# Four-branch mixer layer with residual norms and squared-ReLU feed-forward

A Trainium2 kernel in Tile, and a series of changes to it. Each change is traced through the code, then its result is given.

The kernel transposes the 256 × 1024 input once, splits it into a float32r high part and a remainder, and multiplies it by column chunks of `w_in` that are split the same way. Four branches (gated attention with a compressed path, plain attention, a gated convolution and a chunked recurrence) each write their share of `mixh` and `mixl`. The `w_out` matmuls, a layer norm, sixteen feed-forward groups and a second norm follow. PSUM is divided into four tags of two banks, "mm", "tt", "hg" and "acc", and the split weights pass through the pools `raws`, `his` and `los`. Dependencies through tiles order the engines, a tile takes its slot at its first write and gives it up after its last access, and `at_` only sets priorities.

## The inputs

The reference program's inputs, by name, type and shape:

~~~text
x: float32 [1, 256, 1024]
w_in: float32 [1, 1024, 2956]
nsa_cmp_pe: float32 [1, 2, 32, 64]
nsa_cmp_w1: float32 [1, 2, 2048, 256]
nsa_cmp_b1: float32 [1, 2, 256]
nsa_cmp_w2: float32 [1, 2, 256, 64]
conv_dw_w: float32 [1, 31, 256]
conv_dw_b: float32 [1, 256]
conv_ln_g: float32 [1, 256]
conv_ln_b: float32 [1, 256]
conv_pw_w: float32 [1, 256, 256]
hgrn_lb_logits: float32 [1, 256]
hgrn_norm_g: float32 [1, 256]
w_out: float32 [1, 1024, 1024]
ln1_g: float32 [1, 1024]
ln1_b: float32 [1, 1024]
w_ff1: float32 [1, 1024, 4096]
w_ff2: float32 [1, 4096, 1024]
ln2_g: float32 [1, 1024]
ln2_b: float32 [1, 1024]
rel_bias: float32 [8, 32]
~~~

## The kernel

This version passes the check below.

~~~python
from contextlib import ExitStack
import numpy as np
import concourse.bass as bass
import concourse.tile as tile
from concourse import mybir
from concourse._compat import with_exitstack
F32 = mybir.dt.float32
F32R = mybir.dt.float32r
U32 = mybir.dt.uint32
AF = mybir.ActivationFunctionType
ALU = mybir.AluOpType
PSUM = bass.MemoryType.PSUM
DRAM = bass.MemoryType.DRAM
P = 128
S = 256
D = 1024
KT = D // P
D_FF = 4096
NC_CMP = 15
LEVELS = (32, 16, 8, 4, 2, 1)
ALPHA = 2.0 ** 0.25
LN_EPS = 1e-5
RMS_EPS = 1e-6
BIG = 3.0e38
C_ID, C_MEAN, C_BLK, C_HOT, C_LEV = 0, 128, 256, 384, 768
C_END = C_LEV + 64 * len(LEVELS)
R_DW, R_DB, R_CG, R_CB, R_HG, R_G1, R_B1, R_PE, R_BC = 0, 62, 64, 66, 68, 70, 78, 86, 118
R_END = 122
def shape_constants():
    c = np.zeros((P, C_END), np.float32)
    c[:, C_ID:C_ID + P] = np.eye(P)
    c[:, C_MEAN:C_MEAN + P] = 1.0 / 256.0
    for a in (0, 64):
        c[a:a + 64, C_BLK + a:C_BLK + a + 64] = 1.0 / 64.0
    d = np.arange(383) - 127
    n = np.maximum(d, 1)
    large = 16 + (np.log(n / 16.0) / np.log(8.0) * 16 + 1e-9).astype(np.int64)
    bucket = np.where(d < 16, np.maximum(d, 0), np.minimum(large, 31))
    bucket = np.where(d < 0, 32, bucket)
    c[bucket, C_HOT + np.arange(383)] = -1.0
    s = np.arange(P)[:, None]
    for i, b in enumerate(LEVELS):
        up = np.arange(P).reshape(-1, 2, b)[:, 1].reshape(1, -1)
        ok = (s // (2 * b) == up // (2 * b)) & (s % (2 * b) < b)
        c[:, C_LEV + 64 * i:C_LEV + 64 * (i + 1)] = ok
    return c
@with_exitstack
def layer(ctx, tc, I, const, out):
    nc = tc.nc
    V, A, T, G = nc.vector, nc.scalar, nc.tensor, nc.gpsimd
    cst = ctx.enter_context(tc.tile_pool(name="cst", bufs=1))
    raws = ctx.enter_context(tc.tile_pool(name="raws", bufs=5))
    his = ctx.enter_context(tc.tile_pool(name="his", bufs=3))
    los = ctx.enter_context(tc.tile_pool(name="los", bufs=3))
    wk = ctx.enter_context(tc.tile_pool(name="wk", bufs=1))
    dr = ctx.enter_context(tc.tile_pool(name="dr", bufs=1, space=DRAM))
    ps = ctx.enter_context(tc.tile_pool(name="ps", bufs=1, space=PSUM))
    def at_(rank):
        tc.cur_priority = int(rank * 10000)
    BUFS = dict(h=8, c=3, a=6)
    def t2_(tag, name, dt=F32):
        return wk.tile([P, 2, S], dt, name=name, tag=tag, bufs=BUFS[tag])
    def log_sigmoid(dst, z):
        A.activation(dst, z, AF.Abs)
        A.activation(dst, dst, AF.Exp, scale=-1.0)
        A.activation(dst, dst, AF.Ln, bias=1.0)
        V.scalar_tensor_tensor(dst, z, 0.0, dst, op0=ALU.min, op1=ALU.subtract)
    def bank(tag, shape, bufs):
        return ps.tile(shape, F32, name=tag, tag=tag, bufs=bufs)
    def mmbank():
        return bank("mm", [P, 2, S], 2)
    def tbank(shape):
        return bank("tt", shape, 2)
    def hbank(shape):
        return bank("hg", shape, 2)
    def abank(shape):
        return bank("acc", shape, 2)
    x = I["x"][0]
    def load_x(tiles, halves):
        for c in range(0, D, D // halves):
            for t in range(2):
                nc.sync.dma_start(tiles[t][:, c:c + D // halves], x[P * t:P * t + P, c:c + D // halves])
        return tiles
    cc = cst.tile([P, C_END], F32, name="cc")
    xn = load_x([wk.tile([P, D], F32, name="xn", tag="t4", bufs=3) for _ in range(2)], 2)
    nc.scalar.dma_start(cc[:, :C_MEAN], const[:, :C_MEAN])
    relb = cst.tile([8, 32], F32, name="relb")
    nc.scalar.dma_start(relb, I["rel_bias"])
    nc.scalar.dma_start(cc[:33, C_HOT:C_LEV], const[:33, C_HOT:C_LEV])
    A.preload_act_table_set("natural_log_exp_and_others")
    ident = cc[:, C_ID:C_ID + P]
    mean_m = cc[:, C_MEAN:C_MEAN + P]
    blk_m = cc[:, C_BLK:C_BLK + P]
    rows = cst.tile([P, P], F32, name="rows")
    for r0, n, name in ((R_DW, 62, "conv_dw_w"), (R_DB, 2, "conv_dw_b"), (R_CG, 2, "conv_ln_g"),
                        (R_CB, 2, "conv_ln_b"), (R_HG, 2, "hgrn_norm_g"), (R_G1, 8, "ln1_g"),
                        (R_B1, 8, "ln1_b"), (R_PE, 32, "nsa_cmp_pe"), (R_BC, 4, "nsa_cmp_b1")):
        ap = I[name]
        G.dma_start(rows[r0:r0 + n, :], bass.AP(tensor=ap.tensor, offset=ap.offset, ap=[[P, n], [1, P]]))
    G.dma_start(cc[:, C_MEAN:C_HOT], const[:, C_MEAN:C_HOT])
    G.dma_start(cc[:, C_LEV:], const[:, C_LEV:])
    class Weight:
        def __init__(self, rank, shape, pieces, step):
            at_(rank)
            a, b = shape
            self.raw = raws.tile([P, 2048], F32, name="raw")[:, :a * b].rearrange("p (a b) -> p a b", a=a)
            for i, j, k, l, src in pieces:
                nc.sync.dma_start(self.raw[:, i:j, k:l], src)
            self.h = his.tile([P, 2048], F32R, name="hi")[:, :a * b].rearrange("p (a b) -> p a b", a=a)
            self.l = los.tile([P, 2048], F32R, name="lo")[:, :a * b].rearrange("p (a b) -> p a b", a=a)
            for i in range(0, a, step):
                j = min(a, i + step)
                A.activation(self.h[:, i:j], self.raw[:, i:j], AF.Copy)
                V.tensor_tensor(self.l[:, i:j], self.raw[:, i:j], self.h[:, i:j].bitcast(F32), op=ALU.subtract)
    def w_cols(rank, w, *ranges, step=4):
        w = w.rearrange("(k p) n -> p k n", p=P)
        pieces, o = [], 0
        for a, b in ranges:
            pieces += [(k, k + step, o, o + b - a, w[:, k:k + step, a:b]) for k in range(0, KT, step)]
            o += b - a
        return Weight(rank, (KT, o), pieces, step)
    def w_rows(rank, w, r0, n):
        w = w[r0:r0 + n * P, :].rearrange("(k p) n -> p k n", p=P)
        return Weight(rank, (n, w.shape[2]), [(0, n, 0, w.shape[2], w)], 1)
    chunk_no = iter(range(100))
    def in_cols(*ranges, step=4):
        c = next(chunk_no)
        w = w_cols(R_SPLIT + c, I["w_in"][0], *ranges, step=step)
        w.rank = R_PROJ + c
        return w
    R_SPLIT, R_EVAC, R_HGRN, R_CONV, R_CMP, R_NSA, R_MOBA, R_PROJ, R_TAPS, R_WO = (
        100, 150, 200, 210, 215, 220, 230, 300, 400, 500)
    R_NORM, R_ACT, R_FSPLIT, R_FF = 600, 640, 650, 700
    xh = wk.tile([P, KT, S], F32R, name="xh", tag="xh")
    xl = wk.tile([P, KT, S], F32R, name="xl", tag="xl")
    for k in range(0, KT, 2):
        pt = (tbank if k % 4 else hbank)([P, 2, S])
        for i in range(2):
            for t in range(2):
                T.transpose(pt[:, i, P * t:P * t + P], xn[t][:, P * (k + i):P * (k + i) + P], ident)
        A.activation(xh[:, k:k + 2], pt, AF.Copy)
        V.tensor_tensor(xl[:, k:k + 2], pt, xh[:, k:k + 2].bitcast(F32), op=ALU.subtract)
    def proj_t(w, tiles=2):
        at_(w.rank)
        dst = mmbank()
        for i in range(tiles):
            for k in range(KT):
                h, l = w.h[:, k, P * i:P * i + P], w.l[:, k, P * i:P * i + P]
                T.matmul(dst[:, i], h, xh[:, k], start=(k == 0), stop=False)
                T.matmul(dst[:, i], h, xl[:, k], start=False, stop=False)
                T.matmul(dst[:, i], l, xh[:, k], start=False, stop=(k == KT - 1))
        at_(R_EVAC)
        return dst
    def proj_n(w):
        at_(w.rank)
        n = w.h.shape[2]
        dst = mmbank()
        for t in range(2):
            for k in range(KT):
                h, l = xh[:, k, P * t:P * t + P], xl[:, k, P * t:P * t + P]
                T.matmul(dst[:, t, :n], h, w.h[:, k], start=(k == 0), stop=False)
                T.matmul(dst[:, t, :n], h, w.l[:, k], start=False, stop=False)
                T.matmul(dst[:, t, :n], l, w.h[:, k], start=False, stop=(k == KT - 1))
        at_(R_EVAC)
        return dst
    def evac(tag, name, src, scale=1.0):
        dst = t2_(tag, name)
        A.activation(dst, src, AF.Copy, scale=scale)
        return dst
    mixh = wk.tile([P, KT, S], F32R, name="mixh")
    mixl = wk.tile([P, KT, S], F32R, name="mixl")
    def mixed(k, src):
        pairs = [(mixh[:, 2 * k:2 * k + 2], mixl[:, 2 * k:2 * k + 2], src)] if not isinstance(src, list) else [
            (mixh[:, 2 * k + p], mixl[:, 2 * k + p], src[p]) for p in range(2)]
        for h, l, v in pairs:
            A.activation(h, v, AF.Copy)
            V.tensor_tensor(l, v, h.bitcast(F32), op=ALU.subtract)
    flat = lambda t: t.rearrange("p a s -> p (a s)")
    at_(R_HGRN + 2)
    relT = cst.tile([33, 8], F32, name="relT")
    pb = hbank([32, 8])
    T.transpose(pb, relb, ident[:8, :8])
    V.memset(relT[32:33, :], -BIG)
    V.tensor_copy(relT[:32, :], pb)
    pb2 = hbank([8, 384])
    T.matmul(pb2, relT, cc[:33, C_HOT:C_HOT + 384], start=True, stop=True)
    relv = cst.tile([8, 384], F32, name="relv")
    V.tensor_copy(relv, pb2)
    rel_d = dr.tile([8, 384], F32, name="rel_d")
    G.dma_start(rel_d, relv)
    toep = cst.tile([P, 8, S], F32, name="toep", tag="gb", bufs=1)
    G.dma_start(toep, bass.AP(tensor=rel_d.tensor, offset=rel_d.offset, ap=[[1, P], [384, 8], [1, S]]))
    def neg_bias(h0, nh, first, step, n):
        a = toep[:, h0, S - 1 - first:]
        dims = [list(a.ap[0])] + ([[2 * S, nh]] if nh > 1 else []) + [[-step, n]]
        return bass.AP(tensor=a.tensor, offset=a.offset, ap=dims)
    def scores(qT, kT, hb):
        res = []
        for t in range(2):
            n = P * (t + 1)
            pr_ = wk.tile([P, 4, n], F32, name=f"p{t}", tag="t4" if t else "a", bufs=3 if t else BUFS["a"])
            mx = wk.tile([P, 4], F32, name=f"mx{t}", tag=f"mx{t}", bufs=2)
            sm = wk.tile([P, 4], F32, name=f"sm{t}", tag=f"sm{t}", bufs=2)
            for r in range(2):
                pp = tbank([P, 2, n])
                q = slice(64 * r, 64 * r + 64)
                for h in (r, r + 2):
                    T.matmul(pp[:, h // 2], qT[q, h // 2, P * t:P * t + P], kT(h)[q, :n], start=True, stop=True)
                for h in (r, r + 2):
                    V.tensor_tensor_reduce(out=pr_[:, h], in0=pp[:, h // 2], in1=neg_bias(hb + h, 1, S - n, 1, n),
                                           op0=ALU.add, op1=ALU.min, scale=1.0, scalar=BIG, accum_out=mx[:, h:h + 1])
            for h in range(4):
                A.activation(pr_[:, h], pr_[:, h], AF.Exp, scale=-1.0, bias=mx[:, h:h + 1], accum_out=sm[:, h:h + 1])
            res.append((pr_, sm))
        return res
    def weigh(res, g):
        for t in range(2):
            pr_, sm = res[t]
            V.reciprocal(sm, sm)
            if g is not None:
                V.tensor_tensor(sm, sm, gate[:, t, :, g], op=ALU.mult)
            for h in range(4):
                A.activation(pr_[:, h], pr_[:, h], AF.Copy, scale=sm[:, h:h + 1])
    def p_trans(res):
        p0 = wk.tile([P, 4, S], F32, name="pt0", tag="t4", bufs=3)
        p1 = wk.tile([P, 4, P], F32, name="pt1", tag="a", bufs=BUFS["a"])
        for dst, t, s in ((p0[:, :, :P], 0, 0), (p0[:, :, P:], 1, 0), (p1, 1, 1)):
            pt_ = tbank([P, 4, P])
            for h in range(4):
                T.transpose(pt_[:, h], res[t][0][:, h, P * s:P * s + P], ident)
            A.activation(dst, pt_, AF.Copy)
        return p0, p1
    def pv(po, pts, vv, first, last):
        p0, p1 = pts
        for p in range(2):
            for r in range(2):
                h = 2 * p + r
                o = po[p][64 * r:64 * r + 64]
                T.matmul(o, vv(0, h), p0[:, h], start=first, stop=False)
                T.matmul(o[:, P:], vv(1, h), p1[:, h], start=False, stop=last)
    def half_tiles(r):
        return [(t, p, slice(64 * r, 64 * r + 64)) for t in range(2) for p in range(2)]
    qm_w = in_cols((652, 908), step=2)
    km_w = in_cols((908, 1164))
    qm = evac("a", "qm", proj_t(qm_w), -0.125)
    vm_w = in_cols((1164, 1420))
    km = evac("a", "km", proj_t(km_w))
    at_(R_MOBA)
    res = scores(qm, lambda h: km[:, h // 2], 4)
    weigh(res, None)
    pts = p_trans(res)
    vm = evac("a", "vm", proj_n(vm_w))
    at_(R_MOBA + 1)
    pom = [abank([P, S]) for _ in range(2)]
    pv(pom, pts, lambda s, h: vm[:, s, 64 * h:64 * h + 64], True, True)
    mixed(1, pom)
    at_(R_HGRN)
    pr = hbank([P, R_END])
    T.transpose(pr, rows[:R_END, :], ident[:R_END, :R_END])
    cols = cst.tile([P, R_END], F32, name="cols")
    V.tensor_copy(cols, pr)
    eps_rms = cst.tile([P, 1], F32, name="eps_rms")
    G.memset(eps_rms, RMS_EPS)
    eps_ln = cst.tile([P, 1], F32, name="eps_ln")
    G.memset(eps_ln, LN_EPS)
    cg_w = in_cols((1676, 1932))
    ca_w = in_cols((1420, 1676))
    at_(R_CONV)
    hc = wk.tile([P, 2, 30 + S], F32, name="hc")
    G.memset(hc[:, :, :30], 0.0)
    pcg = proj_t(cg_w)
    tg = t2_("c", "tg")
    log_sigmoid(tg, pcg)
    A.activation(tg, tg, AF.Exp)
    pca = proj_t(ca_w)
    V.tensor_tensor(hc[:, :, 30:], tg, pca, op=ALU.mult)
    at_(R_TAPS)
    yc = t2_("c", "yc")
    for k in range(31):
        for i in range(2):
            w = cols[:, R_DW + 2 * k + i:R_DW + 2 * k + i + 1]
            if k == 0:
                V.tensor_scalar(yc[:, i], hc[:, i, k:k + S], w, cols[:, R_DB + i:R_DB + i + 1],
                                op0=ALU.mult, op1=ALU.add)
            else:
                V.scalar_tensor_tensor(yc[:, i], hc[:, i, k:k + S], w, yc[:, i], op0=ALU.mult, op1=ALU.add)
    n1_w = in_cols((256, 448), (512, 576))
    n2_w = in_cols((448, 512), (576, 652))
    pk = proj_t(n1_w)
    kvc = wk.tile([P, S], F32, name="kvc")
    kk = [wk.tile([P, S], F32, name=f"kk{i}") for i in range(2)]
    ksw = [wk.tile([P, S], F32, name=f"ksw{i}") for i in range(2)]
    A.activation(kvc, pk[:, 0], AF.Copy)
    V.tensor_copy(ksw[0], pk[:, 1])
    for i in range(2):
        G.memset(kk[i][:, S - 1:], 0.0)
        G.dma_start(kk[i][:64, :], kvc[64 * i:64 * i + 64, :])
        G.dma_start(kk[i][64:, :S - 1], kvc[64 * i:64 * i + 64, 1:])
    G.dma_start(ksw[1][:64, :], ksw[0][64:, :])
    G.dma_start(ksw[1][64:, :], ksw[0][:64, :])
    qn_w = in_cols((0, 256))
    pn = proj_n(n2_w)
    vn = wk.tile([P, 2, 140], F32, name="vn")
    A.activation(vn, pn[:, :, :140], AF.Copy)
    at_(R_NSA)
    gate = wk.tile([P, 2, 4, 3], F32, name="gate")
    gflat = gate.rearrange("p t h f -> p t (h f)")
    log_sigmoid(gflat, vn[:, :, 128:140])
    A.activation(gate, gate, AF.Exp)
    qn = evac("a", "qn", proj_t(qn_w), -0.125)
    at_(R_NSA + 1)
    pon = [abank([P, S]) for _ in range(2)]
    res = scores(qn, lambda h: ksw[h % 2], 0)
    weigh(res, 1)
    pv(pon, p_trans(res), lambda s, h: vn[:, s, 0:64], True, False)
    res = scores(qn, lambda h: ksw[1 - h % 2], 0)
    weigh(res, 2)
    pv(pon, p_trans(res), lambda s, h: vn[:, s, 64:128], False, False)
    f_w = in_cols((2188, 2444))
    q_w = in_cols((1932, 2188))
    pz = proj_t(f_w)
    at_(R_HGRN)
    logf = t2_("h", "logf")
    log_sigmoid(logf, pz)
    kf = t2_("h", "kf")
    V.tensor_tensor(kf, logf, pz, op=ALU.subtract)
    A.activation(kf, kf, AF.Exp)
    scan_m = cst.tile([P, 2 * S], F32, name="scan_m")
    G.memset(scan_m, 1.0)
    G.memset(scan_m.rearrange("p (a b) -> p a b", b=64)[:, :, 0:1], 0.0)
    cum = t2_("h", "cum")
    V.tensor_tensor_scan(flat(cum), scan_m, flat(logf), 0.0, op0=ALU.mult, op1=ALU.add)
    i_w = in_cols((2444, 2700))
    qf = evac("h", "qf", proj_t(q_w))
    g_w = in_cols((2700, 2956))
    iv = evac("h", "iv", proj_n(i_w))
    at_(R_CMP)
    blk = [wk.tile([P, 16, 32], F32, name=f"blk{i}", tag="c", bufs=BUFS["c"]) for i in range(2)]
    for i in range(2):
        G.memset(blk[i], 0.0)
        src = bass.AP(tensor=kk[i].tensor, offset=kk[i].offset, ap=[list(kk[i].ap[0]), [2, 16], [16, NC_CMP]])
        pe = cols[:, R_PE + 16 * i:R_PE + 16 * i + 16]
        V.tensor_tensor(blk[i][:, :, :NC_CMP], src, pe[:, :, None].to_broadcast([P, 16, NC_CMP]), op=ALU.add)
    w1 = I["nsa_cmp_w1"][0]
    ph = hbank([P, S])
    for c in range(2):
        chunk = []
        for i in range(2):
            raw = raws.tile([P, 2048], F32, name="raw").rearrange("p (a b) -> p a b", a=8)
            nc.sync.dma_start(raw, w1[i, 1024 * c:1024 * c + 1024, :].rearrange("(k p) n -> p k n", p=P))
            chunk.append(raw)
        for j in range(8):
            for i in range(2):
                a = 64 * i + 32 * (j % 2)
                T.matmul(ph[a:a + 32, :], blk[i][:, 8 * c + j, :], chunk[i][:, j, :],
                         start=(c == 0 and j < 2), stop=(c == 1 and j >= 6))
    w2 = cst.tile([P, 2, 2, 64], F32, name="w2")
    G.dma_start(w2, I["nsa_cmp_w2"][0].rearrange("i (k p) n -> p i k n", p=P))
    w2k = cst.tile([P, 2, 2, 64], F32, name="w2k")
    for r in range(2):
        G.tensor_copy(w2k[:, :, r, :], w2[:, 0])
    hid = wk.tile([P, S], F32, name="hid", tag="s1", bufs=2)
    A.activation(hid, ph, AF.Copy)
    pht = hbank([P, 2, 2, 32])
    selr = cst.tile([P, 2, 32], F32, name="selr")
    for i in range(2):
        V.tensor_tensor(selr[:, i], ident[:, 64 * i:64 * i + 32], ident[:, 64 * i + 32:64 * i + 64], op=ALU.add)
    for c in range(2):
        T.matmul(pht[:, c], hid[:, P * c:P * c + P], selr, start=True, stop=True)
    u = wk.tile([P, 2, 2, 32], F32, name="u")
    b1 = cols[:, R_BC:R_BC + 4].rearrange("p (i c) -> p c i", i=2)
    V.tensor_tensor(u, pht, b1[:, :, :, None].to_broadcast([P, 2, 2, 32]), op=ALU.add)
    u2 = wk.tile([P, 2, 2, 32], F32, name="u2")
    u3 = wk.tile([P, 2, 2, 32], F32, name="u3")
    c0 = 2.0 * float(np.sqrt(2.0 / np.pi))
    V.tensor_tensor(u2, u, u, op=ALU.mult)
    V.tensor_scalar(u2, u2, 0.044715 * c0, c0, op0=ALU.mult, op1=ALU.add)
    V.tensor_tensor(u2, u2, u, op=ALU.mult)
    log_sigmoid(u3, u2)
    A.activation(u3, u3, AF.Exp)
    V.tensor_tensor(u3, u3, u, op=ALU.mult)
    hv4 = wk.tile([P, 2, 4, 32], F32, name="hv4")
    V.tensor_copy(hv4, u3[:, :, 1][:, :, None].to_broadcast([P, 2, 4, 32]))
    pkc = hbank([P, 2, 64])
    for c in range(2):
        T.matmul(pkc[:, 0, :32], w2k[:, c].rearrange("p r n -> p (r n)"), u3[:, c, 0, :], start=(c == 0), stop=(c == 1))
    for c in range(2):
        T.matmul(pkc[:, 1], hv4[:, c].rearrange("p r n -> p (r n)"), w2[:, 1, c], start=(c == 0), stop=(c == 1))
    kcT = wk.tile([P, 32], F32, name="kcT")
    V.tensor_copy(kcT, pkc[:, 0, :32])
    vc4 = wk.tile([P, 64], F32, name="vc4")
    V.tensor_copy(vc4, pkc[:, 1])
    pc = wk.tile([P, 2, 4, 32], F32, name="pc")
    G.memset(pc, 0.0)
    cm = wk.tile([P, 8], F32, name="cm")
    cs = wk.tile([P, 8], F32, name="cs")
    pcs = [tbank([P, 4, 32]) for _ in range(2)]
    for r in range(2):
        for i, (t, p, q) in enumerate(half_tiles(r)):
            T.matmul(pcs[r][:, i], qn[q, p, P * t:P * t + P], kcT[q, :], start=True, stop=True)
    for t in range(2):
        n = 15 if t else 7
        pct_, cmt, cst_ = pc[:, t, :, :n], cm[:, 4 * t:4 * t + 4], cs[:, 4 * t:4 * t + 4]
        for r in range(2):
            V.tensor_tensor(pc[:, t, r::2, :n], pcs[r][:, 2 * t:2 * t + 2, :n],
                            neg_bias(r, 2, 31 if t else 159, 16, n), op=ALU.add)
        V.tensor_reduce(out=cmt, in_=pct_, op=ALU.min, axis=mybir.AxisListType.X)
        V.tensor_scalar(cmt, cmt, 1.0e38, None, op0=ALU.min)
        V.tensor_tensor(pct_, cmt[:, :, None].to_broadcast([P, 4, n]), pct_, op=ALU.subtract)
        A.activation(pct_, pct_, AF.Exp)
        V.tensor_reduce(out=cst_, in_=pct_, op=ALU.add, axis=mybir.AxisListType.X)
        V.tensor_scalar(cst_, cst_, 1e-30, None, op0=ALU.max)
        V.reciprocal(cst_, cst_)
        V.tensor_tensor(cst_, cst_, gate[:, t, :, 0], op=ALU.mult)
        V.tensor_tensor(pct_, pct_, cst_[:, :, None].to_broadcast([P, 4, n]), op=ALU.mult)
    pct = tbank([P, 2, P])
    for t in range(2):
        T.transpose(pct[:, t], pc[:, t].rearrange("p h n -> p (h n)"), ident)
    pcT = wk.tile([P, 2, P], F32, name="pcT", tag="s1", bufs=2)
    V.tensor_copy(pcT, pct)
    for p in range(2):
        for r in range(2):
            h = 2 * p + r
            T.matmul(pon[p][64 * r:64 * r + 64], vc4[32 * h:32 * h + 32, :],
                     pcT[32 * h:32 * h + 32].rearrange("p t s -> p (t s)"), start=False, stop=True)
    mixed(0, pon)
    at = wk.tile([P, 2, 4, P], F32, name="at")
    a01 = t2_("h", "a01").rearrange("p a (b s) -> p (a b) s", b=2)
    def lev_split(t, b):
        v = flat(t).rearrange("p (n u b) -> p n u b", u=2, b=b)
        return v[:, :, 0], v[:, :, 1]
    def hgrn_exp(b):
        dd = t2_("h", "dd")
        lo, up = lev_split(cum, b)
        dlo, dup = lev_split(dd, b)
        ref = lo[:, :, b - 1:b].to_broadcast(list(lo.shape))
        V.tensor_tensor(dlo, ref, lo, op=ALU.subtract)
        if b == 64:
            V.tensor_copy(dup, up)
        else:
            V.tensor_tensor(dup, up, ref, op=ALU.subtract)
        return dd
    def hgrn_qk(dd, b):
        A.activation(dd, dd, AF.Exp)
        qk = t2_("h", "qk")
        for o, e, a in zip(lev_split(qk, b), lev_split(dd, b), (lev_split(kf, b)[0], lev_split(qf, b)[1])):
            V.tensor_tensor(o, e, a, op=ALU.mult)
        return qk
    for r in range(2):
        pd = hbank([P, 4, P])
        for i, (t, p, q) in enumerate(half_tiles(r)):
            T.matmul(pd[:, i], qf[q, p, P * t:P * t + P], kf[q, p, P * t:P * t + P], start=True, stop=True)
        V.tensor_tensor(at[:, r], pd, ident[:, None, :].to_broadcast([P, 4, P]), op=ALU.mult)
    for li, b in enumerate(LEVELS):
        qk = hgrn_qk(hgrn_exp(b), b)
        up = lev_split(qk, b)[1].rearrange("p (a n) b -> p a n b", a=2)
        nb = 64 // b
        msk = cc[:, C_LEV + 64 * li:C_LEV + 64 * (li + 1)].bitcast(U32).rearrange("p (n b) -> p n b", b=b)
        for r in range(2):
            pl = hbank([P, 4, 64])
            for i, (t, p, q) in enumerate(half_tiles(r)):
                T.matmul(pl[:, i], qk[q, p, P * t:P * t + P], up[q, p, nb * t:nb * t + nb], start=True, stop=True)
            dst = at[:, r].rearrange("p a (n u b) -> p a n u b", u=2, b=b)[:, :, :, 1]
            V.copy_predicated(dst, msk[:, None].to_broadcast([P, 4, nb, b]), pl.rearrange("p a (n b) -> p a n b", b=b))
    dd = hgrn_exp(64)
    last = lambda c: cum[:, :, 64 * c + 63:64 * c + 64].to_broadcast([P, 2, 64])
    cblk = lambda t, c: t[:, :, 64 * c:64 * c + 64]
    de = t2_("h", "de")
    V.tensor_tensor(cblk(de, 0), cblk(dd, 0), last(1), op=ALU.add)
    V.tensor_tensor(cblk(de, 1), last(1), cblk(cum, 1), op=ALU.subtract)
    V.tensor_copy(cblk(de, 2), cblk(cum, 2))
    V.tensor_tensor(cblk(de, 3), cblk(cum, 3), last(2), op=ALU.add)
    qk = hgrn_qk(dd, 64)
    for r in range(2):
        pl = hbank([64, 4, 64])
        for i, (t, p, q) in enumerate(half_tiles(r)):
            T.matmul(pl[:, i], qk[q, p, P * t:P * t + 64], qk[q, p, P * t + 64:P * t + P], start=True, stop=True)
        A.activation(at[:64, r, :, 64:], pl, AF.Copy)
    A.activation(de, de, AF.Exp)
    qk = t2_("h", "qk")
    V.tensor_tensor(qk[:, :, :P], de[:, :, :P], kf[:, :, :P], op=ALU.mult)
    V.tensor_tensor(qk[:, :, P:], de[:, :, P:], qf[:, :, P:], op=ALU.mult)
    for r in range(2):
        pl = hbank([P, 2, P])
        q = slice(64 * r, 64 * r + 64)
        for p in range(2):
            T.matmul(pl[:, p], qk[q, p, :P], qk[q, p, P:], start=True, stop=True)
        A.activation(a01[:, r::2], pl, AF.Copy)
    pg = proj_t(g_w)
    gg = t2_("h", "gg")
    log_sigmoid(gg, pg)
    at_(R_HGRN + 1)
    po = [abank([P, S]) for _ in range(2)]
    for p in range(2):
        for r in range(2):
            h = 2 * p + r
            o = po[p][64 * r:64 * r + 64]
            vv = [iv[:, t, 64 * h:64 * h + 64] for t in range(2)]
            T.matmul(o[:, :P], vv[0], at[:, r, p], start=True, stop=True)
            T.matmul(o[:, P:], vv[0], a01[:, h], start=True, stop=False)
            T.matmul(o[:, P:], vv[1], at[:, r, 2 + p], start=False, stop=True)
    osq = t2_("h", "osq")
    for p in range(2):
        A.activation(osq[:, p], po[p], AF.Square)
    pm = hbank([P, 2, S])
    T.matmul(pm, blk_m, osq, start=True, stop=True)
    rs = t2_("h", "rs")
    A.activation(rs, pm, AF.Ln, bias=eps_rms)
    V.scalar_tensor_tensor(rs, rs, -0.5, gg, op0=ALU.mult, op1=ALU.add)
    A.activation(rs, rs, AF.Exp)
    for p in range(2):
        V.scalar_tensor_tensor(rs[:, p], po[p], cols[:, R_HG + p:R_HG + p + 1], rs[:, p], op0=ALU.mult, op1=ALU.mult)
    mixed(3, rs)
    at_(R_CONV + 1)
    pw = cst.tile([P, 2, S], F32, name="pw")
    G.dma_start(pw, I["conv_pw_w"][0].rearrange("(k p) n -> p k n", p=P))
    pmn = mmbank()[:, 0]
    for i in range(2):
        T.matmul(pmn, mean_m, yc[:, i], start=(i == 0), stop=(i == 1))
    V.tensor_tensor(yc, yc, pmn[:, None, :].to_broadcast([P, 2, S]), op=ALU.subtract)
    ysq = t2_("c", "ysq")
    A.activation(ysq, yc, AF.Square)
    pvr = mmbank()[:, 0]
    for i in range(2):
        T.matmul(pvr, mean_m, ysq[:, i], start=(i == 0), stop=(i == 1))
    rc = wk.tile([P, S], F32, name="rc", tag="s1", bufs=2)
    A.activation(rc, pvr, AF.Ln, bias=eps_ln)
    A.activation(rc, rc, AF.Exp, scale=-0.5)
    V.tensor_tensor(yc, yc, rc[:, None, :].to_broadcast([P, 2, S]), op=ALU.mult)
    for i in range(2):
        V.tensor_scalar(yc[:, i], yc[:, i], cols[:, R_CG + i:R_CG + i + 1], cols[:, R_CB + i:R_CB + i + 1],
                        op0=ALU.mult, op1=ALU.add)
    log_sigmoid(ysq, yc)
    A.activation(ysq, ysq, AF.Exp)
    V.tensor_tensor(yc, yc, ysq, op=ALU.mult)
    pco = mmbank()
    for o in range(2):
        for i in range(2):
            T.matmul(pco[:, o], pw[:, i, P * o:P * o + P], yc[:, i], start=(i == 0), stop=(i == 1))
    mixed(2, pco)
    order = (1, 0, 2, 3)
    wo = {k: w_rows(R_SPLIT + next(chunk_no), I["w_out"][0], 256 * k, 2) for k in order}
    def gain_bias(n):
        gb = cst.tile([P, 2, D], F32, name="gb", tag="gb", bufs=1)
        for i, c in enumerate("gb"):
            ap = I[f"ln{n}_{c}"]
            G.dma_start(gb[:, i], bass.AP(tensor=ap.tensor, offset=ap.offset, ap=[[0, P], [1, D]]))
        return gb
    at_(R_WO)
    gb1 = gain_bias(1)
    pwo = [[flat(mmbank()) for c in range(2)], [tbank([P, 512]) for c in range(2)]]
    for ki, k in enumerate(order):
        for t in range(2):
            for c in range(2):
                sl = slice(512 * c, 512 * c + 512)
                for j in range(2):
                    h, l = mixh[:, 2 * k + j, P * t:P * t + P], mixl[:, 2 * k + j, P * t:P * t + P]
                    T.matmul(pwo[t][c], h, wo[k].h[:, j, sl], start=(ki == 0 and j == 0), stop=False)
                    T.matmul(pwo[t][c], h, wo[k].l[:, j, sl], start=False, stop=False)
                    T.matmul(pwo[t][c], l, wo[k].h[:, j, sl], start=False, stop=(ki == 3 and j == 1))
    at_(R_SPLIT + next(chunk_no))
    x1 = raws.tile([P, 2, D], F32, name="raw")
    x1 = load_x([x1[:, t] for t in range(2)], 1)
    def norm(dst, res, banks):
        st = wk.tile([P, 2, 6], F32, name="st", tag="st", bufs=2)
        for c in range(2):
            V.scalar_tensor_tensor(dst[:, 512 * c:512 * c + 512], res[:, 512 * c:512 * c + 512], ALPHA, banks[c],
                                   op0=ALU.mult, op1=ALU.add)
            V.bn_stats(st[:, c], dst[:, 512 * c:512 * c + 512])
        mv = wk.tile([P, 2], F32, name="mv", tag="mv", bufs=2)
        V.bn_aggr(mv, st)
        y = wk.tile([P, 3], F32, name="nw", tag="nw", bufs=2)
        ve = y[:, 2:3]
        V.tensor_scalar(ve, mv[:, 1:2], LN_EPS, None, op0=ALU.add)
        A.activation(y[:, 0:1], ve, AF.Ln)
        A.activation(y[:, 0:1], y[:, 0:1], AF.Exp, scale=-0.5)
        V.scalar_tensor_tensor(y[:, 1:2], y[:, 0:1], y[:, 0:1], ve, op0=ALU.mult, op1=ALU.mult)
        V.tensor_scalar(y[:, 1:2], y[:, 1:2], -0.5, 1.5, op0=ALU.mult, op1=ALU.add)
        V.tensor_tensor(y[:, 0:1], y[:, 0:1], y[:, 1:2], op=ALU.mult)
        return mv[:, 0:1], y[:, 0:1]
    x1h = wk.tile([P, KT, S], F32R, name="x1h", tag="xh")
    x1l = wk.tile([P, KT, S], F32R, name="x1l", tag="xl")
    for t in range(2):
        at_(R_NORM + t)
        r = x1[t]
        mu, rstd = norm(r, r, pwo[t])
        for k0 in range(0, KT, 4):
            V.tensor_scalar(r[:, P * k0:P * k0 + 512], r[:, P * k0:P * k0 + 512], mu, rstd, op0=ALU.subtract, op1=ALU.mult)
            pt = (abank if k0 else hbank)([P, 4, P])
            f = wk.tile([P, 4, P], F32, name="f1", tag="h", bufs=BUFS["h"])
            for k in range(4):
                T.transpose(pt[:, k], r[:, P * (k0 + k):P * (k0 + k) + P], ident)
            hs = x1h[:, k0:k0 + 4, P * t:P * t + P]
            for k in range(4):
                gc, bc = cols[:, R_G1 + k0 + k:R_G1 + k0 + k + 1], cols[:, R_B1 + k0 + k:R_B1 + k0 + k + 1]
                A.activation(hs[:, k], pt[:, k], AF.Identity, scale=gc, bias=bc)
                V.tensor_scalar(f[:, k], pt[:, k], gc, bc, op0=ALU.mult, op1=ALU.add)
            V.tensor_tensor(x1l[:, k0:k0 + 4, P * t:P * t + P], f, hs.bitcast(F32), op=ALU.subtract)
        at_(R_FF + 50)
        V.tensor_tensor(r, r, gb1[:, 0], op=ALU.mult)
        V.tensor_tensor(r, r, gb1[:, 1], op=ALU.add)
    NG = D_FF // 256
    po2 = [[b([P, 512]) for c in range(2)] for b in (tbank, hbank)]
    def ff1(g):
        w = w_cols(R_FSPLIT + g, I["w_ff1"][0], (256 * g, 256 * g + 256))
        w2_ = w_rows(R_FSPLIT + g + 0.5, I["w_ff2"][0], 256 * g, 2)
        at_(R_FF + 2 * g)
        pf = mmbank()
        for i in range(2):
            for k in range(KT):
                h, l = w.h[:, k, P * i:P * i + P], w.l[:, k, P * i:P * i + P]
                T.matmul(pf[:, i], h, x1h[:, k], start=(k == 0), stop=False)
                T.matmul(pf[:, i], h, x1l[:, k], start=False, stop=False)
                T.matmul(pf[:, i], l, x1h[:, k], start=False, stop=(k == KT - 1))
        at_(R_ACT)
        sq = t2_("h", "fs")
        A.activation(sq, pf, AF.Relu)
        V.tensor_tensor(sq, sq, sq, op=ALU.mult)
        hh = t2_("h", "fh", F32R)
        A.activation(hh, sq, AF.Copy)
        ll = t2_("h", "fl", F32R)
        V.tensor_tensor(ll, sq, hh.bitcast(F32), op=ALU.subtract)
        return w2_, hh, ll
    def ff2(g, w, hh, ll):
        at_(R_FF + 2 * g + 3)
        for t in range(2):
            for i in range(2):
                h, l = hh[:, i, P * t:P * t + P], ll[:, i, P * t:P * t + P]
                for c in range(2):
                    sl = slice(512 * c, 512 * c + 512)
                    T.matmul(po2[t][c], h, w.h[:, i, sl], start=(g == 0 and i == 0), stop=False)
                    T.matmul(po2[t][c], h, w.l[:, i, sl], start=False, stop=False)
                    T.matmul(po2[t][c], l, w.h[:, i, sl], start=False, stop=(g == NG - 1 and i == 1))
    prev = ff1(0)
    for g in range(1, NG):
        cur = ff1(g)
        ff2(g - 1, *prev)
        prev = cur
    ff2(NG - 1, *prev)
    at_(R_FF + 60)
    gb2 = gain_bias(2)
    for t in range(2):
        at_(R_NORM + 10 + t)
        r = x1[t]
        mu, rstd = norm(r, r, po2[t])
        for c in range(2):
            sl = slice(512 * c, 512 * c + 512)
            V.scalar_tensor_tensor(r[:, sl], r[:, sl], mu, gb2[:, 0, sl], op0=ALU.subtract, op1=ALU.mult)
            V.scalar_tensor_tensor(r[:, sl], r[:, sl], rstd, gb2[:, 1, sl], op0=ALU.mult, op1=ALU.add)
            nc.sync.dma_start(out[0, P * t:P * t + P, sl], r[:, sl])
_INS = ["x", "w_in", "nsa_cmp_pe", "nsa_cmp_w1", "nsa_cmp_b1", "nsa_cmp_w2", "conv_dw_w", "conv_dw_b",
        "conv_ln_g", "conv_ln_b", "conv_pw_w", "hgrn_norm_g", "w_out", "ln1_g", "ln1_b", "w_ff1", "w_ff2",
        "ln2_g", "ln2_b", "rel_bias"]
def kernel(**inputs):
    import concourse.bacc as bacc
    from concourse.bass_utils import run_bass_kernel_spmd
    nc = bacc.Bacc("TRN2", target_bir_lowering=False, num_devices=1)
    arrays, aps = {}, {}
    for name in _INS:
        a = np.ascontiguousarray(inputs[name])
        arrays[f"in_{name}_dram"] = a
        aps[name] = nc.dram_tensor(f"in_{name}_dram", a.shape, mybir.dt.from_np(a.dtype), kind="ExternalInput").ap()
    c = shape_constants()
    arrays["in_const_dram"] = c
    const = nc.dram_tensor("in_const_dram", c.shape, F32, kind="ExternalInput").ap()
    out = nc.dram_tensor("out_0_dram", (1, S, D), F32, kind="ExternalOutput").ap()
    with tile.TileContext(nc, schedule_with_timeline_sim=True) as tc:
        layer(tc, aps, const, out)
    r = run_bass_kernel_spmd(nc, [arrays], core_ids=[0])
    return r.results[0]["out_0_dram"]
~~~

## The check

Each version is built for the chip and then run in the instruction-level simulator with its race detector on. The run must end, and the outputs must be finite and agree with the reference within bounds. A version can fail by a data race (a PSUM bank conflict among them), a semaphore race, a deadlock, NaN or inf, wrong values, a read of memory that it has not written, or a refusal by the build. The simulator fills memory that was never written with NaN and refuses most reads of bytes that still belong to an earlier tile. Tile gives a tile its slot at its first write; tiles of one tag take their slots in the order in which the code first writes them, while other ready work may be reordered; a deadlock over slots is found when the kernel is built.

## Change 1, to the kernel above

~~~diff
--- before.py
+++ after.py
@@ -548,7 +548,7 @@
         return gb
     at_(R_WO)
     gb1 = gain_bias(1)
-    pwo = [[flat(mmbank()) for c in range(2)], [tbank([P, 512]) for c in range(2)]]
+    pwo = [[flat(mmbank()) for c in range(2)], [hbank([P, 512]) for c in range(2)]]
     for ki, k in enumerate(order):
         for t in range(2):
             for c in range(2):
@@ -586,7 +586,7 @@
         mu, rstd = norm(r, r, pwo[t])
         for k0 in range(0, KT, 4):
             V.tensor_scalar(r[:, P * k0:P * k0 + 512], r[:, P * k0:P * k0 + 512], mu, rstd, op0=ALU.subtract, op1=ALU.mult)
-            pt = (abank if k0 else hbank)([P, 4, P])
+            pt = abank([P, 4, P])
             f = wk.tile([P, 4, P], F32, name="f1", tag="h", bufs=BUFS["h"])
             for k in range(4):
                 T.transpose(pt[:, k], r[:, P * (k0 + k):P * (k0 + k) + P], ident)
~~~

The second pair of banks in `pwo` now comes from `hbank` instead of `tbank`, and every `pt` in the first normalisation loop comes from `abank`. Two things are to be checked: whether every "hg" tile before `pwo[1]` is released without waiting on the `w_out` matmuls, and whether the four `pt` tiles can take turns in the two "acc" slots once `po` has been read.

In code order the last "hg" tiles ahead of `pwo[1]` are the two `pl` tiles that feed `a01`, then `pm`. Each `pl` is read by `A.activation(a01[:, r::2], pl, AF.Copy)` and `pm` by `A.activation(rs, pm, AF.Ln, bias=eps_rms)`. `pm` comes from `osq`, and `rs` goes on into `mixed(3, rs)`, which the `w_out` matmuls read. The dependence runs from these tiles towards `pwo`, so both slots become free for `pwo[1]`. `norm(r, r, pwo[t])` at `t` = 1 then reads both banks, which frees them for `po2[1]`.

The "acc" tiles are now `pom`, `pon`, `po`, two each, then four `pt`. A `pt` transposes `r`, which needs complete `pwo` sums, and those include `rs`, whose computation was the last reader of `po`. Both slots are therefore free at the first `pt`. Each `pt` takes four transposes in separate 128-column quarters and is read by the `AF.Identity` activations and by `V.tensor_scalar(f[:, k], ...)`. These write `x1h` and one of eight "h" slots and need no later `pt`, so the third and fourth `pt` follow in turn.

Verdict: it passes the check.

Result: the version passed the check.

## Change 2, to the kernel above

~~~diff
--- before.py
+++ after.py
@@ -97,8 +97,8 @@
                         (R_B1, 8, "ln1_b"), (R_PE, 32, "nsa_cmp_pe"), (R_BC, 4, "nsa_cmp_b1")):
         ap = I[name]
         G.dma_start(rows[r0:r0 + n, :], bass.AP(tensor=ap.tensor, offset=ap.offset, ap=[[P, n], [1, P]]))
-    G.dma_start(cc[:, C_MEAN:C_HOT], const[:, C_MEAN:C_HOT])
-    G.dma_start(cc[:, C_LEV:], const[:, C_LEV:])
+    relb = cst.tile([8, 32], F32, name="relb")
+    G.dma_start(relb, I["rel_bias"])
     class Weight:
         def __init__(self, rank, shape, pieces, step):
             at_(rank)
@@ -176,6 +176,38 @@
             A.activation(h, v, AF.Copy)
             V.tensor_tensor(l, v, h.bitcast(F32), op=ALU.subtract)
     flat = lambda t: t.rearrange("p a s -> p (a s)")
+    at_(R_HGRN)
+    pr = hbank([P, R_END])
+    T.transpose(pr, rows[:R_END, :], ident[:R_END, :R_END])
+    cols = cst.tile([P, R_END], F32, name="cols")
+    V.tensor_copy(cols, pr)
+    eps_rms = cst.tile([P, 1], F32, name="eps_rms")
+    G.memset(eps_rms, RMS_EPS)
+    eps_ln = cst.tile([P, 1], F32, name="eps_ln")
+    G.memset(eps_ln, LN_EPS)
+    def half_tiles(r):
+        return [(t, p, slice(64 * r, 64 * r + 64)) for t in range(2) for p in range(2)]
+    cg_w = in_cols((1676, 1932), step=2)
+    ca_w = in_cols((1420, 1676))
+    at_(R_CONV)
+    hc = wk.tile([P, 2, 30 + S], F32, name="hc")
+    G.memset(hc[:, :, :30], 0.0)
+    pcg = proj_t(cg_w)
+    tg = t2_("c", "tg")
+    log_sigmoid(tg, pcg)
+    A.activation(tg, tg, AF.Exp)
+    pca = proj_t(ca_w)
+    V.tensor_tensor(hc[:, :, 30:], tg, pca, op=ALU.mult)
+    at_(R_TAPS)
+    yc = t2_("c", "yc")
+    for k in range(31):
+        for i in range(2):
+            w = cols[:, R_DW + 2 * k + i:R_DW + 2 * k + i + 1]
+            if k == 0:
+                V.tensor_scalar(yc[:, i], hc[:, i, k:k + S], w, cols[:, R_DB + i:R_DB + i + 1],
+                                op0=ALU.mult, op1=ALU.add)
+            else:
+                V.scalar_tensor_tensor(yc[:, i], hc[:, i, k:k + S], w, yc[:, i], op0=ALU.mult, op1=ALU.add)
     at_(R_HGRN + 2)
     relT = cst.tile([33, 8], F32, name="relT")
     pb = hbank([32, 8])
~~~

The change replaces the loads of `cc` from `C_MEAN` to `C_HOT` and from `C_LEV` on with a load of `relb`, and inserts the `cols` and convolution code before the bias table. Two things are to be checked: whether every column of `cc` that is read has been written, and whether repeated tiles such as `relb`, `cols` and `hc` each get their single slot.

Two loads write `cc`. `nc.scalar.dma_start(cc[:, :C_MEAN], const[:, :C_MEAN])` fills columns 0 to 127 on all partitions, and the load of `cc[:33, C_HOT:C_LEV]` fills columns 384 to 767 on 33 partitions. `C_END` is 768 + 64 × 6 = 1152, so columns 128 to 383 and 768 to 1151 hold nothing. `msk` starts at `C_LEV`, so `V.copy_predicated` reads columns 768 to 831 at `li` = 0. `mean_m` (128 to 255) is an operand of the `pmn` matmuls and `blk_m` (256 to 383) of the `pm` matmul. All three read parts of `cc` that were never written.

The single slots do turn over. The first `relb` is done once its load lands, and the second then takes the slot and feeds `pb`. The first `cols` and `hc` are read by the 62 inserted tap instructions, which wait on `rows`, `cg_w` and `ca_w` and on nothing from the second copies. The schedule can be built, and the run stops at a read of unwritten `cc` columns. On a chip the masks and averaging factors would be missing as well.

Verdict: it reads memory that it has not written, or goes out of bounds.

Result: the version read memory that it had not written, or went out of bounds.

~~~text
RuntimeError: Attempt to read data for sbuf tensor cc_75 (id: 6) accessed memory that's uninitialized
~~~

## Change 3, to the kernel above

~~~diff
--- before.py
+++ after.py
@@ -514,13 +514,13 @@
     at_(R_CONV + 1)
     pw = cst.tile([P, 2, S], F32, name="pw")
     G.dma_start(pw, I["conv_pw_w"][0].rearrange("(k p) n -> p k n", p=P))
-    pmn = mmbank()[:, 0]
+    pmn = hbank([P, S])
     for i in range(2):
         T.matmul(pmn, mean_m, yc[:, i], start=(i == 0), stop=(i == 1))
     V.tensor_tensor(yc, yc, pmn[:, None, :].to_broadcast([P, 2, S]), op=ALU.subtract)
     ysq = t2_("c", "ysq")
     A.activation(ysq, yc, AF.Square)
-    pvr = mmbank()[:, 0]
+    pvr = hbank([P, S])
     for i in range(2):
         T.matmul(pvr, mean_m, ysq[:, i], start=(i == 0), stop=(i == 1))
     rc = wk.tile([P, S], F32, name="rc", tag="s1", bufs=2)
~~~

The convolution's two statistics tiles, `pmn` and `pvr`, become `[P, S]` tiles from `hbank` instead of halves of tiles from `mmbank`. Two things are to be checked: whether the "hg" tiles written before `pmn`, up to `pm`, are released without waiting on the convolution, and whether each two-matmul accumulation keeps a bank that no other open group's `start=True` clears.

The last "hg" tiles up to `pvr` come in the order `pl`, `pl`, `pm`, `pmn`, `pvr`; the `pt` and `po2[1]` tiles follow later. The last two `pl` multiply halves of `qk`, built from `de`, `kf` and `qf`, and are read by `A.activation(a01[:, r::2], pl, AF.Copy)`. `pm` multiplies `osq`, which squares `po`, and `po` needs `iv`, `at`, `a01` and the "acc" slots that `mixed(0, pon)` frees. `A.activation(rs, pm, AF.Ln, bias=eps_rms)` reads `pm`. These inputs come from the `w_in` projections and the compressed path, where `blk0` and `blk1` need the third "c" slot and the one that `tg` frees before the taps, so the recurrence drains first and the slots pass to `pmn` and `pvr`.

A `[P, S]` fp32 tile is 1 KiB per partition, and a PSUM tile is padded to a 2 KiB bank, so `pmn` and `pvr` each own a bank. In each, the matmul at `i` = 0 has `start=True` and the one at `i` = 1 adds. The Trainium skill's page "PSUM — Partial Sum Buffer" states that such a start clears bits only in the bank of its own output. A start in another tile's bank leaves these bits set, so both sums are complete when `V.tensor_tensor` reads `pmn` and the `AF.Ln` activation reads `pvr`.

Verdict: it passes the check.

Result: the version passed the check.

## Change 4, to the kernel above

~~~diff
--- before.py
+++ after.py
@@ -361,7 +361,7 @@
         G.tensor_copy(w2k[:, :, r, :], w2[:, 0])
     hid = wk.tile([P, S], F32, name="hid", tag="s1", bufs=2)
     A.activation(hid, ph, AF.Copy)
-    pht = hbank([P, 2, 2, 32])
+    pht = abank([P, 2, 2, 32])
     selr = cst.tile([P, 2, 32], F32, name="selr")
     for i in range(2):
         V.tensor_tensor(selr[:, i], ident[:, 64 * i:64 * i + 32], ident[:, 64 * i + 32:64 * i + 64], op=ALU.add)
~~~

The tile `pht`, which receives the matmuls of `hid` with `selr`, now comes from `abank` instead of `hbank`. Two things are to be checked: whether the two groups that write `pht[:, c]` with `start=True` keep each other's finished values in one bank, and whether an "acc" slot can become free for `pht` before the last matmuls into `pon`, which use `pcT`.

`pht` is `[P, 2, 2, 32]` in fp32, 512 bytes per partition, inside one bank. `c` = 0 writes its columns 0 to 63 and `c` = 1 its columns 64 to 127, each by one matmul with `start=True, stop=True`. The Trainium skill's page "PSUM — Partial Sum Buffer" states that a start clears the bank's bits and leaves the data. Nothing accumulates onto the first half afterwards, so both values stand.

"acc" has two slots, first written in the order `pom`, `pom`, `pon`, `pon`, `pht`, then `po` and `pt`. `mixed(1, pom)` frees the first pair, and `pv` fills `pon[0]` and `pon[1]` with `last` False in both calls, so two of two slots are held until `mixed(0, pon)`.

`pht` waits for one of them. `u` waits for `pht`, `u3` and `hv4` for `u`, `pkc` for both, and `kcT` and `vc4` for `pkc`. `pcs` waits for `kcT`, then `pc`, `pct` and `pcT` follow. The last matmuls into `pon` wait for `vc4` and `pcT`, and `mixed(0, pon)` waits for them. The circle closes with zero free slots, and `toep`, still to be read in the `pc` loop, keeps "gb" from `gb1`.

Verdict: it deadlocks.

Result: the version deadlocked.

~~~text
DeadlockException: Deadlock detected!
Tile gb_1597 (needed by I-1598, InstDMACopy from kernel.py::547) is waiting for a slot of tag 'gb' (without tag= or offset=, a tile's tag is its name) of pool 'cst' (bufs=1); all of that tag's slots are held by toep_142.
Tile acc_1211 (needed by I-1215, InstMatmult from kernel.py::369) is waiting for a slot of tag 'acc' (without tag= or offset=, a tile's tag is its name) of pool 'ps' (bufs=2); all of that tag's slots are held by acc_807, acc_808.
Tile hi_1591 (needed by I-1593, InstActivation from kernel.py::113) is waiting for a slot of tag 'hi' (without tag= or offset=, a tile's tag is its name) of pool 'his' (bufs=3); all of that tag's slots are held by hi_1567, hi_1575, hi_1583.
[cut]
~~~

## Change 5, to the kernel above

~~~diff
--- before.py
+++ after.py
@@ -342,7 +342,7 @@
         pe = cols[:, R_PE + 16 * i:R_PE + 16 * i + 16]
         V.tensor_tensor(blk[i][:, :, :NC_CMP], src, pe[:, :, None].to_broadcast([P, 16, NC_CMP]), op=ALU.add)
     w1 = I["nsa_cmp_w1"][0]
-    ph = hbank([P, S])
+    ph = abank([P, S])
     for c in range(2):
         chunk = []
         for i in range(2):
@@ -361,7 +361,7 @@
         G.tensor_copy(w2k[:, :, r, :], w2[:, 0])
     hid = wk.tile([P, S], F32, name="hid", tag="s1", bufs=2)
     A.activation(hid, ph, AF.Copy)
-    pht = hbank([P, 2, 2, 32])
+    pht = abank([P, 2, 2, 32])
     selr = cst.tile([P, 2, 32], F32, name="selr")
     for i in range(2):
         V.tensor_tensor(selr[:, i], ident[:, 64 * i:64 * i + 32], ident[:, 64 * i + 32:64 * i + 64], op=ALU.add)
@@ -381,7 +381,7 @@
     V.tensor_tensor(u3, u3, u, op=ALU.mult)
     hv4 = wk.tile([P, 2, 4, 32], F32, name="hv4")
     V.tensor_copy(hv4, u3[:, :, 1][:, :, None].to_broadcast([P, 2, 4, 32]))
-    pkc = hbank([P, 2, 64])
+    pkc = abank([P, 2, 64])
     for c in range(2):
         T.matmul(pkc[:, 0, :32], w2k[:, c].rearrange("p r n -> p (r n)"), u3[:, c, 0, :], start=(c == 0), stop=(c == 1))
     for c in range(2):
~~~

Three tiles of the compression network, `ph`, `pht` and `pkc`, now come from `abank` instead of `hbank`. Two things are to be checked: whether "acc" slots can become free for these tiles while `pon` awaits its matmuls from `vc4` and `pcT`, and whether the `start` flags on the four 32-partition groups of `ph` clear only what each group owns.

"acc" has two slots, and its tiles are first written in the order `pom` twice, `pon` twice, `ph`, `pht`, `pkc`, `po` twice, `pt` twice. `mixed(1, pom)` frees the first pair. Both `pv` calls on `pon` pass `last` as False, so `pon[0]` and `pon[1]` hold both slots until `mixed(0, pon)` has read them.

The first matmul into `ph` waits for one of those slots. `hid` waits for `ph`, `pht` for `hid`, `u` and `u3` for `pht`, `pkc` for `u3`, and `kcT` and `vc4` for `pkc`. `pcs` needs `kcT` and leads to `pcT`; the closing matmuls into `pon` need `vc4` and `pcT`, and `mixed(0, pon)` needs those. With zero slots free the circle is closed. `pht` and `pkc` would meet the same two held slots, but `ph` comes first because `hid` copies it.

The flags are in order. `a = 64 * i + 32 * (j % 2)` gives 0, 32, 64 and 96, and `start` is true once for each. The Trainium skill's page "PSUM — Partial Sum Buffer" limits a clear to the 32-partition quadrants written, which is one group's own. The slots alone stop the build.

Verdict: it deadlocks.

Result: the version deadlocked.

~~~text
DeadlockException: Deadlock detected!
Tile gb_1597 (needed by I-1598, InstDMACopy from kernel.py::547) is waiting for a slot of tag 'gb' (without tag= or offset=, a tile's tag is its name) of pool 'cst' (bufs=1); all of that tag's slots are held by toep_142.
Tile acc_1163 (needed by I-1168, InstMatmult from kernel.py::355) is waiting for a slot of tag 'acc' (without tag= or offset=, a tile's tag is its name) of pool 'ps' (bufs=2); all of that tag's slots are held by acc_807, acc_808.
Tile ysq_1541 (needed by I-1542, InstActivation from kernel.py::522) is waiting for a slot of tag 'c' of pool 'wk' (bufs=3); all of that tag's slots are held by blk0_1157, blk1_1158, yc_541.
[cut]
~~~

## Change 6, to the kernel above

~~~diff
--- before.py
+++ after.py
@@ -533,12 +533,26 @@
     log_sigmoid(ysq, yc)
     A.activation(ysq, ysq, AF.Exp)
     V.tensor_tensor(yc, yc, ysq, op=ALU.mult)
-    pco = mmbank()
+    pco = hbank([P, 2, S])
     for o in range(2):
         for i in range(2):
             T.matmul(pco[:, o], pw[:, i, P * o:P * o + P], yc[:, i], start=(i == 0), stop=(i == 1))
     mixed(2, pco)
-    order = (1, 0, 2, 3)
+    qm_w = in_cols((652, 908))
+    km_w = in_cols((908, 1164))
+    qm = evac("a", "qm", proj_t(qm_w), -0.125)
+    vm_w = in_cols((1164, 1420))
+    km = evac("a", "km", proj_t(km_w))
+    at_(R_MOBA)
+    res = scores(qm, lambda h: km[:, h // 2], 4)
+    weigh(res, None)
+    pts = p_trans(res)
+    vm = evac("a", "vm", proj_n(vm_w))
+    at_(R_MOBA + 1)
+    pom = [abank([P, S]) for _ in range(2)]
+    pv(pom, pts, lambda s, h: vm[:, s, 64 * h:64 * h + 64], True, True)
+    mixed(1, pom)
+    order = (2, 3, 0, 1)
     wo = {k: w_rows(R_SPLIT + next(chunk_no), I["w_out"][0], 256 * k, 2) for k in order}
     def gain_bias(n):
         gb = cst.tile([P, 2, D], F32, name="gb", tag="gb", bufs=1)
~~~

The change takes `pco` from `hbank`, adds another copy of the `qm`, `km`, `vm` attention code after the convolution, and sets `order` to `(2, 3, 0, 1)`. Two things are to be checked: whether `toep` keeps the "gb" slot until the added `scores` call has read it, and whether four `wo` weights can pass through three `his` and `los` slots in the new order.

`toep` and the tile of `gain_bias(1)` share the tag "gb" with `bufs=1`. The added `scores(qm, lambda h: km[:, h // 2], 4)` reads `toep` through `neg_bias` in 2 × 4 = 8 `V.tensor_tensor_reduce` instructions, all ahead of `gb1 = gain_bias(1)`. A tile is released after all its accessors, so the first load of `gb1` waits for those eight reads. They wait for `qm`, `km` and "tt" banks, while `gb1` is first read after `norm`, so there is no circle. The added `pom` takes the slots that the reads of `po` free, and `pco` follows `pm` in "hg".

`wo` is built in the order 2, 3, 0, 1, and the first three fill the `his` and `los` slots. The matmul loop walks the same `order`. At `ki` = 0 it reads `wo[2]` in 24 matmuls that need `mixed(2, pco)` and the four `pwo` banks, which earlier evacuations free. None of these needs `wo[1]`, so `wo[2]` is released and `wo[1]` takes its slots. The added `mixed(1, pom)` rewrites `mixh[:, 2:4]` with the same values before `ki` = 3 reads them.

Verdict: it passes the check.

Result: the version passed the check.
